# A change to a kernel

A Trainium2 kernel in raw Bass. Each change is traced through the code before it is run; then its result is given, and at the end why.

## The inputs

From the reference program:

~~~python
D_MODEL = 1024
BATCH = 1
SEQ = 1024
DEPTH = 1
DEC_BATCH = 8
DEC_SEQ = 1
PAST_LEN = 8192
PAGE_SIZE = 128
EPS = 1e-6
Q_BLOCK = 128
MLA_HEADS = 8
MLA_NOPE = 64
MLA_ROPE = 32
MLA_V = 64
Q_LORA = 256
KV_LORA = 128
ROPE_BASE = 10000.0
MLA_SCALE = (MLA_NOPE + MLA_ROPE) ** -0.5
DSA_HEADS = 8
DSA_HEAD_DIM = 64
DSA_SCALE = DSA_HEAD_DIM ** -0.5
IDX_HEADS = 8
IDX_DIM = 64
IDX_TOPK_MAX = 256
REL_BUCKETS = 32
REL_MAX_DIST = 128
N_EXPERTS = 64
TOP_K = 6
N_GROUPS = 8
TOPK_GROUPS = 4
D_EXPERT = 256
D_SHARED = 256
ROUTED_SCALE = 2.5
EXPERT_BLOCK = 128
MLA_OUT = MLA_HEADS * MLA_V
DSA_OUT = DSA_HEADS * DSA_HEAD_DIM
MIX_WIDTH = MLA_OUT + DSA_OUT
IN_SIZES = (Q_LORA, KV_LORA, MLA_ROPE, DSA_OUT, DSA_OUT, DSA_OUT, IDX_HEADS * IDX_DIM, IDX_DIM, IDX_HEADS)
D_IN = Q_LORA + KV_LORA + MLA_ROPE + 3 * DSA_OUT + IDX_HEADS * IDX_DIM + IDX_DIM + IDX_HEADS
kernel_name = 'hymba_mla_dsa_moe_adaln_step'
~~~

The reference program's inputs, by name, type and shape:

~~~text
x_prompt: float32 [1, 1024, 1024]
x_sample: float32 [8, 1, 1024]
cache_mla_latent: float32 [1, 640, 128, 128]
cache_mla_krope: float32 [1, 640, 128, 32]
cache_dsa_k: float32 [1, 640, 128, 8, 64]
cache_dsa_v: float32 [1, 640, 128, 8, 64]
cache_idx_k: float32 [1, 640, 128, 64]
page_table: int32 [8, 64]
c_prompt: float32 [1, 1024]
c_sample: float32 [8, 1024]
rel_bias: float32 [32, 8]
w_ada: float32 [1, 1024, 6144]
b_ada: float32 [1, 6144]
g_attn_norm: float32 [1, 1024]
w_in: float32 [1, 1024, 2536]
g_q_lora: float32 [1, 256]
w_q_up: float32 [1, 256, 768]
g_kv_lora: float32 [1, 128]
w_kv_up: float32 [1, 128, 1024]
g_mla_qn: float32 [1, 64]
g_mla_qr: float32 [1, 32]
g_mla_kn: float32 [1, 64]
g_mla_kr: float32 [1, 32]
g_dsa_q: float32 [1, 64]
g_dsa_k: float32 [1, 64]
w_out: float32 [1, 1024, 1024]
g_ffn_norm: float32 [1, 1024]
w_router: float32 [1, 1024, 64]
b_router: float32 [1, 64]
w_e_gu: float32 [1, 64, 1024, 512]
w_e_down: float32 [1, 64, 256, 1024]
w_s_gu: float32 [1, 1024, 512]
w_s_down: float32 [1, 256, 1024]
~~~

## The kernel

This version passes the check below. Parts that the changes do not touch are left out, as marked.

~~~python
import math
from contextlib import ExitStack
import numpy as np
import concourse.bass as bass
from concourse import mybir
F32 = mybir.dt.float32
I32 = mybir.dt.int32
U32 = mybir.dt.uint32
BF16 = mybir.dt.bfloat16
ALU = mybir.AluOpType
ACT = mybir.ActivationFunctionType
AX = mybir.AxisListType
RMAX = bass.bass_isa.ReduceOp.max
P = 128
D = 1024
KD = D // P
SEQ, NS, PAST, PAGE = 1024, 8, 8192, 128
NT = SEQ // P
NTOK = SEQ + NS
NPG = PAST // PAGE
EPS = 1e-6
H, NOPE, ROPE, VD = 8, 64, 32, 64
# ... lines 23 to 25 left out
DSA_SCALE = 64 ** -0.5
TOPK = 256
NB_REL = 32
NE, TK, NG, TKG, DE = 64, 6, 8, 4, 256
# ... lines 30 to 36 left out
NQ = -(-(NE + (NTOK * TK - NE) // GRP) // 4)
NQ += NQ % 2
NBLK = 2 * NQ
# ... lines 40 to 46 left out
def shape_constants():
# ... lines 48 to 62 left out
    c["fresh_neg"] = np.where(i % 64 == 63, 0.0, NEG)
    bucket = np.array([t5_bucket(255 - y) for y in range(384)])
    c["rel_onehot"] = (bucket[None, :] == i)
    thr = [min(x for x in range(0, 200) if t5_bucket(x) >= k) for k in range(1, NB_REL)]
# ... lines 67 to 80 stand in the diff
            ep[p, s, 2 * s + p // 8] = 1.0
    c["to_pair"] = ep.reshape(P, NS // 2 * NS)
    c["seq_of"] = (np.minimum(i // 8, 8) == np.arange(NS)[None, :])
    row = np.arange(P)
# ... lines 85 to 112 left out
def build(nc, T):
    root = ExitStack()
    with root:
        sem_cache = {}
        def sem(name):
            if name not in sem_cache:
                sem_cache[name] = nc.alloc_semaphore(name)
            return sem_cache[name]
        stage_name = [""]
        def alloc(ctx):
            def sb(name, shape, dt=F32):
                return ctx.enter_context(nc.sbuf_tensor(stage_name[0] + name, shape, dt))
            def ps(name, dt=F32):
                return ctx.enter_context(nc.psum_tensor(stage_name[0] + name, [P, 512], dt))
            return sb, ps
        sb, _ = alloc(root)
        K = sb("K", [P, CONST.shape[1]])
        G = {"K": K, "c": lambda k: K[:, CONST_AT[k][0]:CONST_AT[k][0] + CONST_AT[k][1]]}
# ... lines 131 to 136 left out
        G["loads"] = sb("loads", [1, 4 * NQ], I32)
        G["nblk"] = sb("nblk", [1, 2], I32)
        G["list"] = sb("list", [P, NBLK], I32)
        G["pages"] = sb("pages", [P, NS // 2], I32)
# ... lines 141 to 146 stand in the diff
            if st is stage_ada:
                weights_in = root.enter_context(ExitStack())
# ... lines 149 to 152 left out
            with ExitStack() as ctx:
                st(nc, T, G, sem, *alloc(ctx))
# ... lines 155 to 157 left out
            nc.clear_and_free_semaphores(list(sem_cache.values()))
            nc.all_engine_barrier()
            sem_cache.clear()
def serial(eng, s):
    n = [0]
    def link(ins):
        n[0] += 1
        ins.then_inc(s, 1)
        eng.wait_ge(s, n[0])
    return link
def stage_ada(nc, T, G, sem, sb, ps):
    K, c = G["K"], G["c"]
    NB3 = 6 * D // 2048
    NW = 3
    cs = sb("cs", [NC9, D])
    sc = sb("sc", [NC9, D])
# ... lines 174 to 181 left out
    s_k, s_c, s_w, s_b = sem("ada_const"), sem("ada_c"), [sem(f"ada_w{i}") for i in range(NW)], sem("ada_b")
    s_sc, s_cT, s_cTs, s_mm, s_mod, s_out, s_z = (sem("ada_" + n) for n in ("silu", "cT", "cTs", "mm", "mod", "out", "z"))
    s_tr, s_gt, s_v = sem("ada_tr"), sem("ada_gt"), sem("ada_v")
# ... lines 185 to 209 left out
        def _(act):
            act.wait_ge(s_c, 64)
            act.activation(sc[:, :], cs[:, :], ACT.Sigmoid).then_inc(s_sc, 1)
            act.wait_ge(s_w[(KD - 1) % NW], 16 * ((KD - 1) // NW + 1))
            for (a, b), s in zip(in_cols(), G["s_win"]):
                act.dma_start(G["Win"][:, :, a:b], T["w_in"][0, :, a:b].rearrange("(k p) n -> p k n", p=P)).then_inc(s, 16)
# ... lines 216 to 264 left out
def tiles():
    return [(t, P if t < NT else NS) for t in range(NT + 1)]
def token_rows(prompt, sample, t):
    return prompt[t * P:(t + 1) * P, :] if t < NT else sample
def stage_in(nc, T, G, sem, sb, ps):
    c = G["c"]
    NTT = NT + 1
    order = [0, 1, 2, 3, NT, 4, 5, 6, 7]
    R_ = [P if i < NT else NS for i in order]
# ... lines 274 to 279 left out
    st, epst = sb("st", [P, 4, NTT]), sb("epst", [P, 1])
# ... lines 281 to 296 left out
    pq, pk, pv = [ps("mq0"), ps("mq1")], ps("mk"), ps("mv")
    pA = pv
    cols = in_cols()
    s_ss, s_rs, s_xn, s_t, s_h, s_p, s_e, s_eps, s_b, s_w2, s_v = (
        sem("in_" + n) for n in ("ss", "rstd", "xn", "t", "h", "p", "evac", "eps", "b", "weights", "v"))
    s_x, s_wc, s_cs = sem("in_x"), G["s_win"], [sem("in_cs0"), sem("in_cs1")]
    s_o, s_qT, s_ckT, s_q, s_root, s_rooted, s_rows, s_tT, s_te, s_rd, s_vc = (
        sem("mx_" + n) for n in ("o", "qT", "ckT", "q", "root", "rooted", "rows", "tT", "te", "stored", "vm"))
# ... lines 305 to 534 left out
            def link(ins):
                go(ins)
                dve.wait_ge(s_v, done[0])
# ... lines 538 to 631 left out
    ctxw, sbw, _ = scoped(nc)
    with ctxw:
        W = sbw("W", [P, U.shape[1]], I32)
        ctx, sb1, ps1 = scoped(nc)
        with ctx:
            prompt_scores(nc, T, G, sem, sb1, ps1, U, W, FIRST, widths, at)
        ctx, sb1, ps1 = scoped(nc)
        with ctx:
            sample_mla(nc, T, G, sem, sb1, ps1, G["pagef"], W, thr, FIRST, widths, at)
    ctx, sb1, ps1 = scoped(nc)
# ... lines 642 to 654 left out
    rb, rb31, vb = sb("rb", [NB_REL, H]), sb("rb31", [NB_REL, H]), sb("vrel", [H, 384])
    pS = [[[ps(f"iS{i}{a}{b}") for b in range(2)] for a in range(2)] for i in range(2)]
    s_k, s_wi, s_q, s_s, s_r, s_a, s_v, s_rel, s_bd, s_bv, s_bo, s_bt = (
        sem("ix_" + n) for n in ("k", "wi", "q", "s", "relu", "acc", "v", "rel", "biasd", "biasv", "biaso", "biast"))
# ... lines 659 to 738 left out
def attend(nc, T, G, sem, sb, ps, U, thr, FIRST, widths, at):
    c = G["c"]
    bias = sb("bias", [P, H, 2 * P])
# ... lines 742 to 745 left out
    qd = [sb(f"qdt{i}", [P, 4, P]) for i in range(2)]
    open_row = sb("open_row", [P, SEQ])
    mb = [sb(f"mb{i}", [P, H, 2 * P]) for i in range(2)]
    S = [[sb(f"S{i}{a}", [P, SEQ]) for a in range(2)] for i in range(2)]
# ... lines 750 to 752 left out
    mx, sm, rs = sb("mx", [P, 2, 2]), sb("sm", [P, 2, 2]), sb("rs", [P, 2, 2])
    mxp = sb("mxp", [P, 2, 2, 4])
    eq, rank, ones = sb("eq", [P, SEQ]), sb("rank", [P, SEQ]), sb("onecol", [P, 1])
# ... lines 756 to 758 left out
    pO = [ps("aO0"), ps("aO1")]
    names = ("S", "nm", "P", "T", "evd", "eva", "O", "on", "row", "mb", "rs", "mx", "v", "fin", "bi")
    s_S, s_nm, s_P, s_T, s_evd, s_eva, s_O, s_on, s_row, s_mb, s_rs, s_mx, s_v, s_fin, s_bi = (sem("at_" + n) for n in names)
    s_q, s_out = [sem("at_q0"), sem("at_q1")], [sem("at_o0"), sem("at_o1")]
    pieces = [(0, 1), (1, 2), (2, 4), (4, 8)]
    s_kv, s_vv = ([sem(f"at_{n}{x}") for x in range(len(pieces))] for n in ("k", "v"))
# ... lines 765 to 782 left out
    with nc.Block() as block:
# ... lines 784 to 925 left out
        def _(dve):
# ... lines 927 to 975 left out
            def norm(n):
# ... lines 977 to 981 left out
                dve.tensor_tensor(O[i % 2][:, 4 * g + p, :], pO[n % 2][:, 0:P], RB[n % 2][:, :], ALU.mult).then_inc(s_on, 1)
# ... lines 983 to 995 left out
def scoped(nc):
    ctx = ExitStack()
    def sb(name, shape, dt=F32):
        return ctx.enter_context(nc.sbuf_tensor(name, shape, dt))
    def ps(name, w=512):
# ... lines 1001 to 1016 stand in the diff
    NG = NP2 * NQ
# ... lines 1018 to 1030 left out
    s_pg, s_q, s_idx, s_qt, s_qb, s_T, s_evd, s_eva, s_S, s_R, s_v, s_z, s_wx, s_wc, s_ws, s_sd = (
        sem("di_" + n) for n in ("pg", "q", "idx", "qt", "qb", "T", "evd", "eva", "S", "R", "v", "z", "wx", "wc", "ws", "sd"))
    s_k = [sem(f"di_k{i}") for i in range(NKI)]
    idx_rows = T["cache_idx_k"][0].rearrange("n (j s) d -> (n j) (s d)", j=NQ)
    fresh = T["o11"].rearrange("l b s d -> (l b s) d")
    with nc.Block() as block:
        @block.sync
        def _(sp):
            sp.dma_start(pages[:, :], T["page_table"].rearrange("(a b) p -> (b p) a", b=2), allow_slow_non_contiguous=True).then_inc(s_pg, 16)
            qi = T["p"][SEQ:NTOK, C_QI:C_QI + 512].rearrange("b (h d) -> b h d", h=H)
            for a in range(2):
                sp.dma_start(qr[:, :, a, :], qi).then_inc(s_q, 16)
            sp.dma_start(wf[:, :], T["wi"][SEQ:NTOK, :]).then_inc(s_q, 16)
            sp.dma_start(fk[:, :], fresh).then_inc(s_q, 16)
        @block.gpsimd
        def _(pool):
            pool.wait_ge(s_idx, 1)
            for g in range(NG):
                if g >= NKI:
                    pool.wait_ge(s_T, 4 * (g - NKI + 1))
                if g >= 4:
                    pool.wait_ge(s_k[(g - 4) % NKI], 16 * ((g - 4) // NKI + 1))
                pool.indirect_dma_start(out=KI[g % NKI][:, :, :].rearrange("p s d -> p (s d)"), out_offset=None, in_=idx_rows,
                                        in_offset=bass.IndirectOffsetOnAxis(ap=idx[:, g // NQ, g % NQ:g % NQ + 1], axis=0)).then_inc(s_k[g % NKI], 16)
# ... lines 1055 to 1170 left out
def sample_mla(nc, T, G, sem, sb, ps, pagef, W, thr, FIRST, widths, at):
# ... lines 1172 to 1177 left out
    NKR = 4
    KC = [sb(f"KC{i}", [P, 16, ROPE]) for i in range(NKR)]
    KF = [sb(f"KF{i}", [P, ROPE]) for i in range(2)]
    LT = [sb(f"LT{i}", [P, 512]) for i in range(3)]
# ... lines 1182 to 1200 left out
    tmp, orow = SQ_[0:64, 0, :], SQ_[0:NS, 1, :]
# ... lines 1202 to 1205 left out
    pO, pF, pD, pC = pN[:, 256:384], pN[:, 384:400], pN[:, 400:416], pN[:, 416:416 + NP2]
# ... lines 1207 to 1210 left out
     s_S, s_fin, s_mx, s_am, s_M, s_ex, s_pv, s_on, s_o2, s_tm, s_g, s_rr, s_ot, s_nc, s_or) = (sem("dm_" + n) for n in names)
    s_l = [sem(f"dm_l{j}") for j in range(8)]
    s_kr, s_f = [sem(f"dm_kr{j}") for j in range(NKR)], [sem("dm_f0"), sem("dm_f1")]
    NSEL = NT - FIRST
    SD = G["SD"]
# ... lines 1216 to 1218 left out
    ujunk, sjunk, wide = sb("ujunk", [P, SEQ], BF16), sb("sjunk", [P, NSL], BF16), sb("wide", [P, SEQ])
# ... lines 1220 to 1223 left out
    s_ct, s_nb, s_cv, s_sc, s_zr, s_zd = (sem("dm_" + n) for n in ("ct", "nb", "cv", "sc", "zr", "zd"))
# ... lines 1225 to 1266 left out
    with nc.Block() as block:
# ... lines 1268 to 1486 left out
        def _(dve):
# ... lines 1488 to 1638 left out
            for u, (pr, ch, k, cnt) in enumerate(uses):
                cg = 9 * pr + ch
                if k >= 0:
                    n = slots_in(cg)
                    for a in range(cnt):
# ... lines 1644 to 1646 left out
                        if kn in picks:
                            uses_ = tau // 3 + 1
                            lo = (n - 1) - tau
                            src = pK[kn % 3][:, 256 + base(tau):256 + base(tau) + 16 * uses_].rearrange("p (s w) -> p s w", w=16)
                            dve.tensor_copy(numc[cg % 2][:, lo:n:3, :], src).then_inc(s_nc, 1)
                        dve.tensor_reduce(ssqc[cg % 2][:, n - 1 - tau, :], SQ[kn % 4].rearrange("p (h d) -> p h d", h=H),
                                          AX.X, ALU.add).then_inc(s_red, 1)
# ... lines 1654 to 1667 left out
                    u_join()
            dve.wait_ge(s_o2, 1)
# ... lines 1670 to 1676 stand in the diff
    junk = sb("zj", [P, NP2, NSL], BF16)
    thr = G["thr"]
    cnt, need, pre = (sb("z" + n, [P, NP2]) for n in ("cnt", "need", "pre"))
    eq, rank, ones = sb("zeq", [P, NP2, NSL]), sb("zrank", [P, NP2, NSL]), sb("zones", [P, NSL])
# ... lines 1681 to 1684 left out
    key, row = sb("zkey", [P, NSL]), sb("zrow", [P, NSL])
    lst = sb("zlst", [32, NP2, 32])
# ... lines 1687 to 1693 stand in the diff
            def total(n, w):
                pe.wait_ge(s_c, n + 1)
                pe.matmul(pC[:, 0:NP2], c(w), cnt[:, :], start=True, stop=True).then_inc(s_p, 1)
# ... lines 1697 to 1699 left out
            for pr in range(NP2):
                pe.wait_ge(s_ab, pr + 1)
# ... lines 1702 to 1704 left out
                m.then_inc(s_l, 1)
            pe.wait_ge(s_i, 32)
            pe.transpose(pG[:, 0:16], ld[0][:, :], c("ident")[0:16, 0:16])
# ... lines 1708 to 1726 stand in the diff
            def count(op, by):
                for pr in range(NP2):
                    x = by if isinstance(by, float) else by[:, pr:pr + 1]
                    link(dve.tensor_scalar(junk[:, pr, :], SD[:, pr, :], x, 0.0, op, ALU.add, accum_out=cnt[:, pr:pr + 1]))
            link(dve.memset(ones[:, :], 1.0))
            count(ALU.is_gt, thr)
            dve.sem_inc(s_c, 1)
            dve.wait_ge(s_p, 1)
# ... lines 1735 to 1739 left out
            dve.sem_inc(s_c, 1)
            dve.wait_ge(s_p, 2)
# ... lines 1742 to 1764 left out
            for pr in range(NP2):
# ... lines 1766 to 1769 left out
                if pr >= 2:
                    dve.wait_ge(s_l, pr - 1)
# ... lines 1772 to 1779 left out
                dve.sem_inc(s_ab, 1)
            dve.wait_ge(s_l, NP2)
            dve.tensor_copy(lst[:, :, :].rearrange("p a b -> p (a b)"), pL[0:32, 0:NP2 * 32]).then_inc(s_lc, 1)
            dve.wait_ge(s_t, 1)
# ... lines 1784 to 1897 stand in the diff
    Wo = sb("Wo", [P, KD, D])
    Wr = sb("Wr", [P, KD, NE])
    mod = {n: (sb("r_" + n, [P, D]), sb("rs_" + n, [NS, D])) for n in ("ga", "sf", "cf")}
    gf = sb("gfr", [P, D])
    mi = sb("mi", [NS, D])
    xi = [sb(f"xi{i}", [P, D]) for i in range(2)]
    x1 = G["z"]
    h2 = [sb(f"h2{i}", [P, D]) for i in range(2)]
    mT = [sb(f"mT{i}", [P, KD, P]) for i in range(2)]
# ... lines 1907 to 1912 stand in the diff
    s_in, s_xi, s_st = [sem("ou_i0"), sem("ou_i1")], [sem("ou_xi0"), sem("ou_xi1")], [sem("ou_s0"), sem("ou_s1")]
    s_w = [sem("ou_w0"), sem("ou_w1")]
    xp, xs = T["x_prompt"][0], T["x_sample"].rearrange("b s d -> (b s) d")
    with nc.Block() as block:
        @block.sync
        def _(sp):
            def constants():
                for j, n in ((2, "ga"), (3, "sf"), (4, "cf")):
                    sp.dma_start(mod[n][0][:, :], T["mod"][NS:NC9, j * D:(j + 1) * D].to_broadcast([P, D])).then_inc(s_m, 16)
# ... lines 1922 to 1957 stand in the diff
            def out(t, R):
                if t < NT:
                    pe.wait_ge(s_in[t % 2], 16 * (t // 2 + 1))
                else:
                    pe.wait_ge(s_mte, 1)
                if t:
                    pe.wait_ge(s_x1, 2 * t)
                for n in range(2):
                    if t == 0:
                        pe.wait_ge(s_w[n], 16)
                    for k in range(KD):
                        m = pe.matmul(pY[n][0:R, :], mT[t % 2][:, k, 0:R], Wo[:, k, n * 512:(n + 1) * 512], start=(k == 0), stop=(k == KD - 1))
                    m.then_inc(s_y, 1)
            def route(t, R):
                pe.wait_ge(s_h, t + 1)
# ... lines 1973 to 1979 left out
                if t:
                    pe.wait_ge(s_lg, t)
# ... lines 1982 to 1991 stand in the diff
        @block.scalar
        def _(act):
            def mt():
                act.wait_ge(s_mt, 1)
# ... lines 1996 to 2001 stand in the diff
                        act.wait_ge(s_r, t)
                    act.activation(hT[:, 4 * n:4 * n + 4, 0:R], pT[n][:, :].rearrange("p (k r) -> p k r", k=4)[:, :, 0:R], ACT.Copy).then_inc(s_hte, 1)
            act.wait_ge(s_z, 1)
            for t, R in tiles():
# ... lines 2006 to 2011 left out
                    act.wait_ge(s_ss, t)
# ... lines 2013 to 2025 stand in the diff
                link(dve.scalar_tensor_tensor(out=A[a][0:R, :], in0=A[a][0:R, :], scalar=1.0, in1=gf[0:R, :], op0=ALU.add, op1=ALU.mult))
            for t, R in tiles():
                a = 0 if t < NT else 1
                if t >= 2:
                    dve.wait_ge(s_st[t % 2], 16 * (t // 2))
                    dve.wait_ge(s_ht, 2 * (t - 1))
                if t == NT:
                    link(dve.memset(h2[t % 2][:, :], 0.0))
# ... lines 2034 to 2039 stand in the diff
                if t:
                    dve.wait_ge(s_r, t)
                    dve.tensor_copy(lg[0:P, t - 1, :], pR[0:P, 0:NE]).then_inc(s_lg, 1)
                dve.wait_ge(s_rt, t + 1)
                link(dve.reciprocal(st[0:R, 2, t:t + 1], st[0:R, 1, t:t + 1]))
# ... lines 2045 to 2050 stand in the diff
    c, lg = G["c"], G["lg"]
    NTT = NT + 1
    sh = [P, NTT, NE]
    SC, BI, S1, S2, SEL, GT, SV = (sb("g" + n, sh) for n in ("SC", "BI", "S1", "S2", "SEL", "GT", "SV"))
    br, ones, tot, car, pre = sb("gbr", [P, NE]), sb("gone", [P, NE]), sb("gtot", sh), sb("gcar", sh), sb("gpre", sh)
    m1, m2, cn, gr = (sb("g" + n, [P, NTT, NG]) for n in ("m1", "m2", "cn", "gr"))
    pw, pe2 = sb("gpw", [P, NTT, NG, NG]), sb("gpe", [P, NTT, NG, NG])
    top, need, sums = sb("gtop", [P, NTT, 8]), sb("gneed", [P, NTT]), sb("gsum", [P, NTT])
    nb, nbi, be = sb("gnb", [P, NE]), sb("gnbi", [P, NE], I32), sb("gbe", [P, NE])
# ... lines 2060 to 2068 left out
    pB, pD, pE, pL = pZ[:, 0:64], pZ[:, 64:128], pZ[:, 128:256], pZ[:, 256:256 + NBLK]
    WG, WD = sb("hWG", [P, KD, 2 * DE]), sb("hWD", [P, 2, D])
    X, Y = [sb(f"hX{i}", [P, D]) for i in range(2)], [sb(f"hY{i}", [P, D]) for i in range(2)]
# ... lines 2072 to 2079 left out
    s_in, s_v, s_sg, s_sel, s_cnt, s_eb, s_AB, s_lt, s_m = (sem("gd_" + n) for n in names)
# ... lines 2081 to 2339 left out
        def _(sp):
            for v in range(4):
                sp.dma_start(G["loads"][0:1, v * NQ:(v + 1) * NQ], G["expert"][v:v + 1, 0:NQ]).then_inc(s_m, 16)
            sp.dma_start(G["nblk"][0:1, 0:1], G["expert"][4:5, 0:1]).then_inc(s_m, 16)
            sp.wait_ge(s_m, 80)
# ... lines 2345 to 2349 left out
    X = [sb(f"{pre}X{i}", [P, D]) for i in range(4)]
# ... lines 2351 to 2358 left out
    s_ix, s_xt, s_xe, s_gu, s_sg, s_a1, s_a, s_at, s_ate, s_y, s_ye, s_k = (sem(pre + n) for n in names)
    s_w, s_wd, s_x = ([sem(f"{pre}{n}{i}") for i in range(4)] for n in ("w", "wd", "x"))
    s_st = [sem(f"{pre}st{i}") for i in range(2)]
# ... lines 2362 to 2371 left out
        def _(sp):
            def weights(i, j):
                load = [sp.value_load(G["loads"][0:1, bass.ds(i * 2 + (v * NQ + j), 1)], min_val=0, max_val=2 * NE - 1) for v in range(4)]
                for v in range(4):
                    sp.wait_ge(s_gu, i * 4 + (2 * j + v // 2 + 3))
                    sp.dma_start(WG[v][:, :, :], T["w_e_gu"][0, bass.ds(load[v] % NE, 1)].rearrange("a (k p) n -> p (a k) n", p=P),
                                 cond=load[v] >= NE, bounds_check="skip_entire_dma").then_inc(s_w[v], 16)
                for v in range(4):
                    sp.wait_ge(s_y, i * 8 + (4 * j + 2 * (v // 2) + 5))
                    sp.dma_start(WD[v][:, :, :], T["w_e_down"][0, bass.ds(load[v] % NE, 1)].rearrange("a (k p) n -> p (a k) n", p=P),
                                 cond=load[v] >= NE, bounds_check="skip_entire_dma").then_inc(s_wd[v], 16)
            run(sp, weights)
        @block.gpsimd
        def _(pool):
            def gather(i, q):
                for u in range(2):
                    b = 2 * q + u
                    pool.wait_ge(s_xt, (i * 4 + b) * 2 + 1)
                    pool.tensor_copy(ix[b][:, :], G["list"][:, bass.ds(i * 4 + b, 1)]).then_inc(s_ix, 1)
                    pool.wait_ge(s_ix, i * 4 + b + 1)
                    pool.sem_inc(s_k, 1)
                    pool.indirect_dma_start(out=X[b][:, :], out_offset=None, in_=T["h2"],
                                            in_offset=bass.IndirectOffsetOnAxis(ap=ix[b][:, 0:1], axis=0)).then_inc(s_x[b], 16)
            run(pool, gather)
# ... lines 2396 to 2507 left out
        def _(sp):
            pairs = sp.value_load(G["nblk"][0:1, 0:1], min_val=1, max_val=NQ)
            for u in range(2):
                sp.wait_ge(s_st[u], pairs * 16 + 16)
            sp.sem_inc(s_z, 1)
# ... lines 2513 to 2522 left out
    s_m, s_v, s_w, s_p, s_t, s_a, s_z, s_o = (sem("cb_" + n) for n in ("m", "v", "w", "p", "t", "a", "z", "o"))
# ... lines 2524 to 2527 left out
        def _(sp):
            sp.dma_start(gf[:, :], T["mod"][NS:NC9, 5 * D:6 * D].to_broadcast([P, D])).then_inc(s_m, 16)
            sp.dma_start(gfs[:, :], T["mod"][0:NS, 5 * D:6 * D]).then_inc(s_m, 16)
            for t, R in tiles():
                sp.wait_ge(s_z, t + 1)
                sp.dma_start(token_rows(y_p, y_s, t), z[0:R, t, :]).then_inc(s_o, 16)
            sp.wait_ge(s_o, 16 * (NT + 1))
        @block.gpsimd
        def _(pool):
            for t, R in tiles():
                if t >= NE_:
                    pool.wait_ge(s_p, t - NE_ + 1)
                    pool.wait_ge(s_a, t - NE_ + 1)
                for k in list(range(NV, TK)) + list(range(NV)):
                    pool.indirect_dma_start(out=E[t % NE_][0:R, k, :], out_offset=None, in_=T["yblk"],
                                            in_offset=bass.IndirectOffsetOnAxis(ap=G["slot"][0:R, t, k:k + 1], axis=0)
                                            ).then_inc((s_ev if k < NV else s_ep)[t % NE_], 16)
        @block.scalar
        def _(act):
            for t, R in tiles():
                if t >= 2:
                    act.wait_ge(s_p, t - 1)
                for k in range(NV, TK):
                    a = act.activation(W[t % 2][0:R, k - NV, 0:R], c("ident")[0:R, 0:R], ACT.Copy, scale=G["gate"][0:R, t, k:k + 1])
                a.then_inc(s_w, 1)
        @block.tensor
        def _(pe):
            for t, R in tiles():
                pe.wait_ge(s_w, t + 1)
                pe.wait_ge(s_ep[t % NE_], 16 * (TK - NV) * (t // NE_ + 1))
                if t >= 2:
                    pe.wait_ge(s_t, t - 1)
                for n in range(2):
                    for k in range(NV, TK):
                        m = pe.matmul(pS[t % 2][n][0:R, :], W[t % 2][0:R, k - NV, 0:R], E[t % NE_][0:R, k, n * 512:(n + 1) * 512],
                                      start=(k == NV), stop=(k == TK - 1))
                m.then_inc(s_p, 1)
# ... lines 2565 to 2598 left out
    arrays, T = {}, {}
# ... lines 2600 to 2602 left out
        T[name] = nc.dram_tensor(f"in_{name}", a.shape, mybir.dt.from_np(a.dtype), kind="ExternalInput").ap()
# ... lines 2604 to 2608 left out
        T[name] = nc.dram_tensor(f"s_{name}", shape, F32).ap()
# ... lines 2610 to 2614 left out
~~~

## The check

Each version is built for the chip and then run in the instruction-level simulator with its race detector on. The run must end, and the outputs must be finite and agree with the reference within bounds. A version can fail by a data race, a semaphore race, a deadlock, NaN or inf, wrong values, a read of memory that it has not written, or a refusal by the build. The simulator fills memory that was never written with NaN and refuses most reads of bytes that still belong to an earlier tile.

## Change 1, to the kernel above

~~~diff
--- before.py
+++ after.py
@@ -67,14 +67,16 @@
     c["rel_from"] = np.array(thr)[None, :] + np.zeros((P, 1))
     c["row8"] = np.where(i == NS, 1.0, 0.0) + np.zeros((1, P))
     hb = np.zeros((P, H, 64))
-    for p in range(64):
+    for p in range(P):
         hb[p, p % 8] = 1.0
     c["own_head"] = hb.reshape(P, 512)
-    es = np.zeros((P, NS, NS))
-    for p in range(16):
-        for s in range(NS):
-            es[p, s, s] = p < 8
-    c["to_row"] = es.reshape(P, NS * NS)
+    es = np.zeros((P, 2, NS))
+    for p in range(P):
+        for s in range(2):
+            es[p, s, 4 * s + p // 32] = p % 32 < 8
+    c["to_row"] = es.reshape(P, 2 * NS)
+    c["col7"] = np.zeros((P, 15))
+    c["col7"][:, 7] = 1.0
     ep = np.zeros((P, NS // 2, NS))
     for p in range(16):
         for s in range(NS // 2):
@@ -141,6 +143,7 @@
         G["pagef"] = sb("pagef", [P, NS // 2])
         G["SD"] = sb("SD", [P, NS // 2, PAGE + 1])
         G["thr"] = sb("sthr", [P, NS // 2])
+        G["gpos"], G["grow"] = sb("gpos", [P, 16]), sb("grow", [P, 16], I32)
         for st in (stage_ada, stage_in, stage_index, stage_prompt, stage_sample, stage_out, stage_dispatch, stage_routed,
                    stage_combine):
             stage_name[0] = st.__name__[6:] + "_"
@@ -1001,16 +1004,7 @@
         return ctx.enter_context(nc.psum_tensor(name, [P, w], F32))
     return ctx, sb, ps
 def stage_sample(nc, T, G, sem, sb, ps):
-    pagef, SD = G["pagef"], G["SD"]
-    gpos, grow = sb("gpos", [P, 16]), sb("grow", [P, 16], I32)
-    qb, kb, vb = sb("qb", [P, NS, 512]), sb("kb", [P, NS, 512]), sb("vb", [P, NS, 512])
-    rel = sb("rel", [P, NB_REL, H])
-    ctx, sb1, ps1 = scoped(nc)
-    with ctx:
-        sample_select(nc, T, G, sem, sb1, ps1, pagef, SD, gpos, grow, qb, kb, vb, rel)
-    ctx, sb1, ps1 = scoped(nc)
-    with ctx:
-        sample_dsa(nc, T, G, sem, sb1, ps1, gpos, grow, qb, kb, vb, rel)
+    sample_select(nc, T, G, sem, sb, ps, G["pagef"], G["SD"], G["gpos"], G["grow"])
 def stage_index(nc, T, G, sem, sb, ps):
     c, pages, pagef, SD = G["c"], G["pages"], G["pagef"], G["SD"]
     NP2, NQ, NKI = NS // 2, 4, 8
@@ -1670,7 +1664,7 @@
             dve.tensor_tensor(tmp, pK[0][0:64, 0:512], c("own_head")[0:64, :], ALU.mult).then_inc(s_tm, 1)
             dve.wait_ge(s_o2, 2)
             dve.tensor_copy(orow, pK[1][0:NS, 0:512]).then_inc(s_or, 1)
-def sample_select(nc, T, G, sem, sb, ps, pagef, SD, gpos, grow, qb, kb, vb, rel):
+def sample_select(nc, T, G, sem, sb, ps, pagef, SD, gpos, grow):
     c = G["c"]
     NP2, NSL = NS // 2, PAGE + 1
     NPOOL = T["cache_idx_k"].shape[1]
@@ -1687,7 +1681,7 @@
     ld = [sb("zld0", [16, P]), sb("zld1", [16, P])]
     gr = sb("zgr", [P, 16])
     pC, pL, pG = ps("zC"), ps("zL"), ps("zG")
-    s_b, s_v, s_c, s_p, s_ab, s_l, s_lc, s_o, s_i, s_t = (sem("dz_" + n) for n in ("b", "v", "c", "p", "ab", "l", "lc", "o", "i", "t"))
+    s_v, s_c, s_p, s_ab, s_l, s_lc, s_o, s_i, s_t = (sem("dz_" + n) for n in ("v", "c", "p", "ab", "l", "lc", "o", "i", "t"))
     with nc.Block() as block:
         @block.tensor
         def _(pe):
@@ -1708,19 +1702,12 @@
             pe.transpose(pG[:, 16:32], ld[1][:, :], c("ident")[0:16, 0:16]).then_inc(s_t, 1)
         @block.sync
         def _(sp):
-            kf, vf = T["o9"].rearrange("l b s h d -> (l b s) (h d)"), T["o10"].rearrange("l b s h d -> (l b s) (h d)")
-            for src, dst in ((T["qd"][SEQ:NTOK, :], qb), (kf, kb), (vf, vb)):
-                for b in range(NS):
-                    sp.dma_start(dst[:, b, :], src[b:b + 1, :].to_broadcast([P, 512])).then_inc(s_b, 16)
-            sp.dma_start(rel[:, :, :].rearrange("p k h -> p (k h)"),
-                         T["rel_bias"].rearrange("(o k) h -> o (k h)", o=1).to_broadcast([P, NB_REL * H])).then_inc(s_b, 16)
             sp.wait_ge(s_lc, 1)
             for a, n in enumerate(("dpos", "drow")):
                 sp.dma_start(T[n].rearrange("n a b -> a n b"), lst[:, :, 16 * a:16 * a + 16]).then_inc(s_o, 16)
             sp.wait_ge(s_o, 32)
             for a, n in enumerate(("dpos", "drow")):
                 sp.dma_start(ld[a][:, :], T[n].rearrange("n (s h a) b -> (n s h) (a b)", s=2, h=2)).then_inc(s_i, 16)
-            sp.wait_ge(s_b, 16 * 25)
         @block.vector
         def _(dve):
             link = serial(dve, s_v)
@@ -1784,114 +1771,6 @@
             link(dve.tensor_copy(gpos[:, :], pG[:, 0:16]))
             link(dve.tensor_scalar(gr[:, :], pG[:, 16:32], float(NPOOL * PAGE - 1), None, ALU.min))
             link(dve.tensor_copy(grow[:, :], gr[:, :]))
-def sample_dsa(nc, T, G, sem, sb, ps, gpos, grow, qb, kb, vb, rel):
-    c = G["c"]
-    KS, VS = sb("KS", [P, 16, 512]), sb("VS", [P, 16, 512])
-    rd = sb("rdd", [P, NB_REL - 1, H])
-    M = sb("yM", [P, 16, NB_REL - 1])
-    M2 = sb("yM2", [P, 16, NB_REL - 1])
-    dist, isf, notf = sb("dist", [P, 16]), sb("isf", [P, 16]), sb("notf", [P, 16])
-    S, sf = sb("yS", [P, 16, H]), sb("sf", [P, NS, H])
-    PN, PF = sb("PN", [P, 16, H]), sb("PF", [P, 16, H])
-    mx, mh = sb("ymx", [P, 16, H]), sb("ymh", [P, NS, H])
-    prod = [sb("prod0", [P, 512]), sb("prod1", [P, 512])]
-    tmp = [sb("ytmp0", [H, 512]), sb("ytmp1", [H, 512])]
-    den = sb("yden", [H, NS])
-    orow = sb("yorow", [NS, 512])
-    pO, pD, pR = [ps("yO0"), ps("yO1")], ps("yD"), ps("yR")
-    s_vv, s_v, s_m, s_M, s_p, s_e, s_o, s_n, s_r, s_c, s_st, s_dn = (
-        sem("dy_" + n) for n in ("vv", "v", "m", "M", "p", "e", "o", "n", "r", "c", "st", "dn"))
-    s_k1 = [sem(f"dy_k{j}") for j in range(16)]
-    k_rows = T["cache_dsa_k"][0].rearrange("n s h d -> (n s) (h d)")
-    v_rows = T["cache_dsa_v"][0].rearrange("n s h d -> (n s) (h d)")
-    with nc.Block() as block:
-        @block.sync
-        def _(sp):
-            sp.wait_ge(s_c, 1)
-            sp.dma_start(T["omix"][SEQ:NTOK, 512:1024], orow[:, :]).then_inc(s_st, 16)
-            sp.wait_ge(s_st, 16)
-        @block.gpsimd
-        def _(pool):
-            for j in range(16):
-                pool.indirect_dma_start(out=KS[:, j, :], out_offset=None, in_=k_rows,
-                                        in_offset=bass.IndirectOffsetOnAxis(ap=grow[:, j:j + 1], axis=0)).then_inc(s_k1[j], 16)
-            for j in range(16):
-                pool.indirect_dma_start(out=VS[:, j, :], out_offset=None, in_=v_rows,
-                                        in_offset=bass.IndirectOffsetOnAxis(ap=grow[:, j:j + 1], axis=0)).then_inc(s_vv, 16)
-            pool.wait_ge(s_m, 1)
-            pool.partition_all_reduce(mx[:, :, :].rearrange("p j h -> p (j h)"), S[:, :, :].rearrange("p j h -> p (j h)"), P, RMAX).then_inc(s_M, 1)
-        @block.scalar
-        def _(act):
-            act.wait_ge(s_m, 2)
-            act.activation(S[:, :, :], S[:, :, :], ACT.Exp).then_inc(s_e, 1)
-        @block.vector
-        def _(dve):
-            link = serial(dve, s_v)
-            link(dve.tensor_scalar(dist[:, :], gpos[:, :], -1.0, float(PAST), ALU.mult, ALU.add))
-            link(dve.tensor_scalar(isf[:, :], gpos[:, :], float(PAST), None, ALU.is_equal))
-            link(dve.tensor_scalar(notf[:, :], isf[:, :], -1.0, 1.0, ALU.mult, ALU.add))
-            link(dve.tensor_tensor(rd[:, :, :], rel[:, 1:NB_REL, :], rel[:, 0:NB_REL - 1, :], ALU.subtract))
-            n = NB_REL - 1
-            link(dve.tensor_tensor(M[:, :, :], dist[:, :].unsqueeze(2).to_broadcast([P, 16, n]),
-                                   c("rel_from").unsqueeze(1).to_broadcast([P, 16, n]), ALU.is_ge))
-            for h in range(H):
-                link(dve.tensor_tensor(M2[:, :, :], M[:, :, :], rd[:, :, h].unsqueeze(1).to_broadcast([P, 16, n]), ALU.mult))
-                link(dve.tensor_reduce(mx[:, :, h], M2[:, :, :], AX.X, ALU.add))
-            link(dve.tensor_tensor(mx[:, :, :], mx[:, :, :], rel[:, 0, :].unsqueeze(1).to_broadcast([P, 16, H]), ALU.add))
-            for b in range(NS):
-                link(dve.tensor_tensor(prod[0][:, :], kb[:, b, :], qb[:, b, :], ALU.mult))
-                link(dve.tensor_reduce(sf[:, b, :], prod[0][:, :].rearrange("p (h d) -> p h d", h=H), AX.X, ALU.add))
-            for j in range(16):
-                dve.wait_ge(s_k1[j], 16)
-                link(dve.tensor_tensor(prod[j % 2][:, :], KS[:, j, :], qb[:, j // 2, :], ALU.mult))
-                link(dve.tensor_reduce(S[:, j, :], prod[j % 2][:, :].rearrange("p (h d) -> p h d", h=H), AX.X, ALU.add))
-                link(dve.tensor_scalar(S[:, j, :], S[:, j, :], notf[:, j:j + 1], None, ALU.mult))
-                link(dve.scalar_tensor_tensor(out=S[:, j, :], in0=sf[:, j // 2, :], scalar=isf[:, j:j + 1], in1=S[:, j, :],
-                                              op0=ALU.mult, op1=ALU.add))
-            link(dve.scalar_tensor_tensor(out=S[:, :, :], in0=S[:, :, :], scalar=DSA_SCALE, in1=mx[:, :, :], op0=ALU.mult, op1=ALU.add))
-            dve.sem_inc(s_m, 1)
-            dve.wait_ge(s_M, 1)
-            m4 = mx[:, :, :].rearrange("p (b a) h -> p b a h", a=2)
-            link(dve.tensor_tensor(mh[:, :, :], m4[:, :, 0, :], m4[:, :, 1, :], ALU.max))
-            s4 = S[:, :, :].rearrange("p (b a) h -> p b a h", a=2)
-            link(dve.tensor_tensor(s4, s4, mh[:, :, :].unsqueeze(2).to_broadcast([P, NS, 2, H]), ALU.subtract))
-            dve.sem_inc(s_m, 1)
-            dve.wait_ge(s_e, 1)
-            link(dve.tensor_tensor(PN[:, :, :], S[:, :, :], notf[:, :].unsqueeze(2).to_broadcast([P, 16, H]), ALU.mult))
-            link(dve.tensor_tensor(PF[:, :, :], S[:, :, :], isf[:, :].unsqueeze(2).to_broadcast([P, 16, H]), ALU.mult))
-            dve.sem_inc(s_p, 1)
-            dve.wait_ge(s_dn, 1)
-            link(dve.reciprocal(den[:, :], pD[0:H, 0:NS]))
-            for b in range(NS):
-                dve.wait_ge(s_o, b + 1)
-                if b >= 2:
-                    dve.wait_ge(s_r, b - 1)
-                dve.scalar_tensor_tensor(out=tmp[b % 2][:, :], in0=pO[b % 2][0:H, :], scalar=den[:, b:b + 1], in1=c("own_head")[0:H, :],
-                                         op0=ALU.mult, op1=ALU.mult).then_inc(s_n, 1)
-            dve.wait_ge(s_r, NS)
-            dve.tensor_copy(orow[:, :], pR[0:NS, :]).then_inc(s_c, 1)
-        @block.tensor
-        def _(pe):
-            pe.wait_ge(s_p, 1)
-            for b in range(NS):
-                for a in range(2):
-                    m = pe.matmul(pD[0:H, b:b + 1], S[:, 2 * b + a, :], c("ones")[:, 0:1], start=(a == 0), stop=(a == 1))
-            m.then_inc(s_dn, 1)
-            pe.wait_ge(s_vv, 256)
-            def fold(b):
-                pe.wait_ge(s_n, b + 1)
-                pe.matmul(pR[0:NS, :], c("to_row")[0:H, b * NS:(b + 1) * NS], tmp[b % 2][:, :], start=(b == 0), stop=(b == NS - 1)).then_inc(s_r, 1)
-            for b in range(NS):
-                if b >= 2:
-                    pe.wait_ge(s_n, b - 1)
-                for a in range(2):
-                    j = 2 * b + a
-                    pe.matmul(pO[b % 2][0:H, :], PN[:, j, :], VS[:, j, :], start=(a == 0), stop=False)
-                    m = pe.matmul(pO[b % 2][0:H, :], PF[:, j, :], vb[:, b, :], start=False, stop=(a == 1))
-                m.then_inc(s_o, 1)
-                if b:
-                    fold(b - 1)
-            fold(NS - 1)
 TOKP = (NT + 1) * P
 def stage_out(nc, T, G, sem, sb, ps):
     c = G["c"]
@@ -1907,6 +1786,25 @@
     hT = sb("hT", [P, KD, P])
     junk, st, epst = sb("ojunk", [P, D]), sb("ost", [P, 3, NT + 1]), sb("oeps", [P, 1])
     lg = G["lg"]
+    gpos, grow = G["gpos"], G["grow"]
+    KS = [sb(f"yK{i}", [P, 512]) for i in range(4)]
+    VS = [sb(f"yV{i}", [P, 512]) for i in range(8)]
+    qb = [sb(f"yq{i}", [P, 512]) for i in range(4)]
+    q8, k8, v8 = (sb(n, [NS, 512]) for n in ("yq8", "yk8", "yv8"))
+    rel, rd = sb("yrel", [P, NB_REL, H]), sb("yrd", [P, NB_REL - 1, H])
+    M, M2 = (sb(n, [P, 16, NB_REL - 1]) for n in ("yM", "yM2"))
+    isf, notf, dist = (sb("y" + n, [P, 16]) for n in ("isf", "notf", "dist"))
+    S, bias, top, X = sb("yS", [P, 16, H]), sb("ybias", [P, 16, H]), sb("ytop", [P, NS, H]), sb("yX", [P, 16, 2 * H])
+    PN = sb("yPN", [P, 16, 32])
+    sfr, sfd = sb("ysfr", [NS, H]), sb("ysfd", [NS, NS, H])
+    tmp = [sb("ytmp0", [P, 512]), sb("ytmp1", [P, 512])]
+    rden = sb("yrden", [NS, H])
+    pO, pF = ps("yO"), ps("yF")
+    s_y8, s_rel, s_q, s_k, s_vg = sem("dy_rows"), sem("dy_rel"), sem("dy_q"), [sem(f"dy_k{j}") for j in range(16)], [sem("dy_v0"), sem("dy_v1")]
+    s_sf, s_sfp, s_sj, s_sc, s_top, s_sub, s_exp, s_p, s_pv, s_tmp, s_den, s_fold, s_mid = (
+        sem("dy_" + n) for n in ("sf", "sfp", "sj", "sc", "top", "sub", "exp", "p", "pv", "tmp", "den", "fold", "mid"))
+    k_rows = T["cache_dsa_k"][0].rearrange("n s h d -> (n s) (h d)")
+    v_rows = T["cache_dsa_v"][0].rearrange("n s h d -> (n s) (h d)")
     pT, pM, pY, pR = [ps(f"oT{i}") for i in range(2)], ps("oM"), [ps("oY0"), ps("oY1")], ps("oR")
     names = ("m", "mt", "mte", "y", "x1", "ss", "rt", "h", "ht", "hte", "r", "lg", "v", "z", "mi")
     s_m, s_mt, s_mte, s_y, s_x1, s_ss, s_rt, s_h, s_ht, s_hte, s_r, s_lg, s_v, s_z, s_mi = (sem("ou_" + n) for n in names)
@@ -1922,36 +1820,66 @@
                     sp.dma_start(mod[n][1][:, :], T["mod"][0:NS, j * D:(j + 1) * D]).then_inc(s_m, 16)
                 sp.dma_start(gf[:, :], T["g_ffn_norm"].to_broadcast([P, D])).then_inc(s_m, 16)
                 sp.dma_start(Wr[:, :, :], T["w_router"][0].rearrange("(k p) n -> p k n", p=P)).then_inc(s_m, 16)
+            def query(b):
+                if b >= 4:
+                    sp.wait_ge(s_sj, 2 * (b - 4) + 2)
+                sp.dma_start(qb[b % 4][:, :], T["qd"][SEQ + b:SEQ + b + 1, :].to_broadcast([P, 512])).then_inc(s_q, 16)
+            def fresh_rows():
+                sp.dma_start(rel[:, :, :].rearrange("p k h -> p (k h)"),
+                             T["rel_bias"].rearrange("(o k) h -> o (k h)", o=1).to_broadcast([P, NB_REL * H])).then_inc(s_rel, 16)
+                sp.dma_start(q8[:, :], T["qd"][SEQ:NTOK, :]).then_inc(s_y8, 16)
+                sp.dma_start(k8[:, :], T["o9"].rearrange("l b s h d -> (l b s) (h d)")).then_inc(s_y8, 16)
+                sp.dma_start(v8[:, :], T["o10"].rearrange("l b s h d -> (l b s) (h d)")).then_inc(s_y8, 16)
             for t, R in tiles():
                 if t >= 2 and t < NT:
                     sp.wait_ge(s_y, 2 * (t - 1))
                 if t < NT:
                     sp.dma_start(mT[t % 2][:, :, :], T["mixT"][:, t * P:(t + 1) * P].rearrange("(k p) s -> p k s", p=P)).then_inc(s_in[t % 2], 16)
                 if t == 0:
-                    sp.dma_start(mi[:, :], T["omix"][SEQ:NTOK, :]).then_inc(s_mi, 16)
+                    fresh_rows()
+                    sp.dma_start(mi[:, 0:512], T["omix"][SEQ:NTOK, 0:512]).then_inc(s_mi, 16)
                     for n in range(2):
                         sp.dma_start(Wo[:, :, n * 512:(n + 1) * 512], T["w_out"][0, :, n * 512:(n + 1) * 512]
                                      .rearrange("(k p) n -> p k n", p=P)).then_inc(s_w[n], 16)
                 if t >= 2:
                     sp.wait_ge(s_x1, 2 * (t - 1))
                 sp.dma_start(xi[t % 2][0:R, :], token_rows(xp, xs, t)).then_inc(s_xi[t % 2], 16)
-                if t == 1:
+                if t == 0:
+                    query(0)
+                elif t == 1:
                     constants()
+                    for b in range(1, 4):
+                        query(b)
+                elif t in (2, 3):
+                    query(2 * t)
+                    query(2 * t + 1)
         @block.gpsimd
         def _(pool):
-            for t, R in tiles():
-                pool.wait_ge(s_h, t + 1)
-                if t == NT:
-                    R2 = P
-                else:
-                    R2 = R
-                pool.dma_start(T["h2"][t * P:t * P + R2, :], h2[t % 2][0:R2, :]).then_inc(s_st[t % 2], 16)
-            pool.wait_ge(s_st[0], 16 * 5)
-            pool.wait_ge(s_st[1], 16 * 4)
+            def key(j):
+                if j >= 4:
+                    pool.wait_ge(s_sj, j - 3)
+                pool.indirect_dma_start(out=KS[j % 4][:, :], out_offset=None, in_=k_rows,
+                                        in_offset=bass.IndirectOffsetOnAxis(ap=grow[:, j:j + 1], axis=0)).then_inc(s_k[j], 16)
+            def value(j):
+                pool.indirect_dma_start(out=VS[j % 8][:, :], out_offset=None, in_=v_rows,
+                                        in_offset=bass.IndirectOffsetOnAxis(ap=grow[:, j:j + 1], axis=0)).then_inc(s_vg[j // 8], 16)
+            for j in range(4):
+                key(j)
+            pool.wait_ge(s_w[1], 16)
+            for j in range(8):
+                value(j)
+            for j in range(4, 16):
+                key(j)
+            pool.wait_ge(s_sc, 1)
+            pool.partition_all_reduce(bias[:, :, :].rearrange("p j h -> p (j h)"), S[:, :, :].rearrange("p j h -> p (j h)"), P, RMAX).then_inc(s_top, 1)
+            pool.wait_ge(s_pv, 1)
+            for j in range(8, 16):
+                value(j)
         @block.tensor
         def _(pe):
             def turn_sample():
                 pe.wait_ge(s_mi, 16)
+                pe.wait_ge(s_mid, 1)
                 for k in range(KD):
                     m = pe.transpose(pM[:, k * NS:(k + 1) * NS], mi[:, k * P:(k + 1) * P], c("ident")[0:NS, 0:NS])
                 m.then_inc(s_mt, 1)
@@ -1982,10 +1910,40 @@
                 for k in range(KD):
                     m = pe.matmul(pR[0:R, 0:NE], hT[:, k, 0:R], Wr[:, k, :], start=(k == 0), stop=(k == KD - 1))
                 m.then_inc(s_r, 1)
+            def fresh_scores():
+                pe.wait_ge(s_sf, 1)
+                pe.matmul(pM[:, 64:128], c("ones")[0:NS, :], sfd[:, :, :].rearrange("b s h -> b (s h)"), start=True, stop=True).then_inc(s_sfp, 1)
+            def values(i):
+                if i == 0:
+                    pe.wait_ge(s_p, 1)
+                    for j in range(16):
+                        m = pe.matmul(pM[0:NS, 128:128 + 2 * H], c("col7")[:, 7 - j // 2:15 - j // 2], X[:, j, :], start=(j == 0), stop=(j == 15))
+                    m.then_inc(s_den, 1)
+                else:
+                    pe.wait_ge(s_tmp, 1)
+                pe.wait_ge(s_vg[i], 128)
+                for a in range(2):
+                    for g in range(4):
+                        j = 2 * (4 * i + g) + a
+                        m = pe.matmul(pO[32 * g:32 * g + 32, :], PN[:, j, :], VS[j % 8][:, :], start=(a == 0), stop=(a == 1))
+                m.then_inc(s_pv, 1)
+            def fold():
+                pe.wait_ge(s_tmp, 2)
+                for i in range(2):
+                    m = pe.matmul(pF[0:NS, :], c("to_row")[:, i * NS:(i + 1) * NS], tmp[i][:, :], start=(i == 0), stop=(i == 1))
+                m.then_inc(s_fold, 1)
             for t, R in tiles():
+                out(t, R)
                 if t == 1:
+                    fresh_scores()
+                if t == 4:
+                    values(0)
+                if t == 5:
+                    values(1)
+                if t == 6:
+                    fold()
+                if t == 7:
                     turn_sample()
-                out(t, R)
                 if t:
                     route(*tiles()[t - 1])
             route(*tiles()[NT])
@@ -1996,6 +1954,9 @@
                 act.wait_ge(s_y, 2 * (NT - 1))
                 act.activation(mT[NT % 2][:, :, 0:NS], pM[:, 0:KD * NS].rearrange("p (k r) -> p k r", k=KD), ACT.Copy).then_inc(s_mte, 1)
             def ht(t, R):
+                act.wait_ge(s_h, t + 1)
+                R2 = P if t == NT else R
+                act.dma_start(T["h2"][t * P:t * P + R2, :], h2[t % 2][0:R2, :]).then_inc(s_st[t % 2], 16)
                 for n in range(2):
                     act.wait_ge(s_ht, 2 * t + n + 1)
                     if t:
@@ -2013,13 +1974,78 @@
                 act.activation(junk[0:R, :], x1[0:R, t, :], ACT.Square, accum_out=st[0:R, 0, t:t + 1]).then_inc(s_ss, 1)
                 act.wait_ge(s_ss, t + 1)
                 act.activation(st[0:R, 1, t:t + 1], st[0:R, 0, t:t + 1], ACT.Sqrt, scale=1.0 / D, bias=epst[0:R, 0:1]).then_inc(s_rt, 1)
+                if t == 3:
+                    act.wait_ge(s_sub, 1)
+                    act.activation(X[:, :, 0:H], S[:, :, :], ACT.Exp).then_inc(s_exp, 1)
             ht(*tiles()[NT])
+            act.wait_ge(s_st[0], 16 * 5)
+            act.wait_ge(s_st[1], 16 * 4)
         @block.vector
         def _(dve):
             link = serial(dve, s_v)
             link(dve.memset(epst[:, :], EPS))
             dve.sem_inc(s_z, 1)
             link(dve.memset(lg[:, :, :], 0.0))
+            def wide(x):
+                return x[:, :].unsqueeze(2).to_broadcast([P, 16, H])
+            def relative_bias():
+                n = NB_REL - 1
+                link(dve.memset(PN[:, :, :], 0.0))
+                link(dve.tensor_scalar(dist[:, :], gpos[:, :], -1.0, float(PAST), ALU.mult, ALU.add))
+                link(dve.tensor_scalar(isf[:, :], gpos[:, :], float(PAST), None, ALU.is_equal))
+                link(dve.tensor_scalar(notf[:, :], isf[:, :], -1.0, 1.0, ALU.mult, ALU.add))
+                link(dve.tensor_tensor(M[:, :, :], dist[:, :].unsqueeze(2).to_broadcast([P, 16, n]),
+                                       c("rel_from").unsqueeze(1).to_broadcast([P, 16, n]), ALU.is_ge))
+                dve.wait_ge(s_rel, 16)
+                link(dve.tensor_tensor(rd[:, :, :], rel[:, 1:NB_REL, :], rel[:, 0:NB_REL - 1, :], ALU.subtract))
+                for h in range(H):
+                    link(dve.tensor_tensor(M2[:, :, :], M[:, :, :], rd[:, :, h].unsqueeze(1).to_broadcast([P, 16, n]), ALU.mult))
+                    link(dve.tensor_reduce(bias[:, :, h], M2[:, :, :], AX.X, ALU.add))
+                link(dve.tensor_tensor(bias[:, :, :], bias[:, :, :], rel[:, 0, :].unsqueeze(1).to_broadcast([P, 16, H]), ALU.add))
+                dve.wait_ge(s_y8, 48)
+                link(dve.tensor_tensor(q8[:, :], q8[:, :], k8[:, :], ALU.mult))
+                link(dve.tensor_reduce(sfr[:, :], q8[:, :].rearrange("b (h d) -> b h d", h=H), AX.X, ALU.add))
+                dve.tensor_tensor(sfd[:, :, :], sfr[:, :].unsqueeze(1).to_broadcast([NS, NS, H]),
+                                  c("ident")[0:NS, 0:NS].unsqueeze(2).to_broadcast([NS, NS, H]), ALU.mult).then_inc(s_sf, 1)
+            def scores(a, b):
+                for j in range(a, b):
+                    dve.wait_ge(s_k[j], 16)
+                    dve.wait_ge(s_q, 16 * (j // 2 + 1))
+                    link(dve.tensor_tensor(KS[j % 4][:, :], KS[j % 4][:, :], qb[j // 2 % 4][:, :], ALU.mult))
+                    dve.tensor_reduce(S[:, j, :], KS[j % 4][:, :].rearrange("p (h d) -> p h d", h=H), AX.X, ALU.add).then_inc(s_sj, 1)
+            def finish_scores():
+                dve.wait_ge(s_sj, 16)
+                link(dve.tensor_tensor(S[:, :, :], S[:, :, :], wide(notf), ALU.mult))
+                dve.wait_ge(s_sfp, 1)
+                f = pM[:, 64:128].rearrange("p (b h) -> p b h", b=NS).unsqueeze(2).to_broadcast([P, NS, 2, H])
+                link(dve.tensor_tensor(X[:, :, H:2 * H].rearrange("p (b a) h -> p b a h", a=2), f,
+                                       isf[:, :].rearrange("p (b a) -> p b a", a=2).unsqueeze(3).to_broadcast([P, NS, 2, H]), ALU.mult))
+                link(dve.tensor_tensor(S[:, :, :], S[:, :, :], X[:, :, H:2 * H], ALU.add))
+                dve.scalar_tensor_tensor(out=S[:, :, :], in0=S[:, :, :], scalar=DSA_SCALE, in1=bias[:, :, :],
+                                         op0=ALU.mult, op1=ALU.add).then_inc(s_sc, 1)
+            def subtract_top():
+                dve.wait_ge(s_top, 1)
+                m4 = bias[:, :, :].rearrange("p (b a) h -> p b a h", a=2)
+                link(dve.tensor_tensor(top[:, :, :], m4[:, :, 0, :], m4[:, :, 1, :], ALU.max))
+                s4 = S[:, :, :].rearrange("p (b a) h -> p b a h", a=2)
+                dve.tensor_tensor(s4, s4, top[:, :, :].unsqueeze(2).to_broadcast([P, NS, 2, H]), ALU.subtract).then_inc(s_sub, 1)
+            def split():
+                dve.wait_ge(s_exp, 1)
+                link(dve.tensor_tensor(PN[:, :, 0:H], X[:, :, 0:H], wide(notf), ALU.mult))
+                dve.tensor_tensor(X[:, :, H:2 * H], X[:, :, 0:H], wide(isf), ALU.mult).then_inc(s_p, 1)
+            def own(i):
+                dve.wait_ge(s_pv, i + 1)
+                dve.tensor_tensor(tmp[i][:, :], pO[:, :], c("own_head"), ALU.mult).then_inc(s_tmp, 1)
+            def sample_rows():
+                r = lambda x: x.rearrange("b (h d) -> b h d", h=H)
+                dve.wait_ge(s_den, 1)
+                link(dve.reciprocal(rden[:, :], pM[0:NS, 128:128 + H]))
+                link(dve.tensor_tensor(r(v8[:, :]), r(v8[:, :]), pM[0:NS, 128 + H:128 + 2 * H].unsqueeze(2).to_broadcast([NS, H, 64]), ALU.mult))
+                dve.wait_ge(s_fold, 1)
+                link(dve.tensor_tensor(v8[:, :], v8[:, :], pF[0:NS, :], ALU.add))
+                dve.tensor_tensor(r(mi[:, 512:1024]), r(v8[:, :]), rden[:, :].unsqueeze(2).to_broadcast([NS, H, 64]), ALU.mult).then_inc(s_mid, 1)
+            relative_bias()
+            scores(0, 2)
             dve.wait_ge(s_m, 128)
             A = mod["cf"]
             for a, R in ((0, P), (1, NS)):
@@ -2034,6 +2060,11 @@
                 dve.wait_ge(s_xi[t % 2], 16 * (t // 2 + 1))
                 for n in range(2):
                     sl = slice(n * 512, (n + 1) * 512)
+                    if n == 1:
+                        if t < 3:
+                            scores(5 * t + 2, 5 * t + 4)
+                        elif t == 3:
+                            subtract_top()
                     dve.wait_ge(s_y, 2 * t + n + 1)
                     link(dve.tensor_tensor(x1[0:R, t, sl], pY[n][0:R, :], mod["ga"][a][0:R, sl], ALU.mult))
                     dve.tensor_tensor(x1[0:R, t, sl], x1[0:R, t, sl], xi[t % 2][0:R, sl], ALU.add).then_inc(s_x1, 1)
@@ -2045,6 +2076,18 @@
                 link(dve.scalar_tensor_tensor(out=h2[t % 2][0:R, :], in0=x1[0:R, t, :], scalar=st[0:R, 2, t:t + 1], in1=A[a][0:R, :],
                                               op0=ALU.mult, op1=ALU.mult))
                 dve.tensor_tensor(h2[t % 2][0:R, :], h2[t % 2][0:R, :], mod["sf"][a][0:R, :], ALU.add).then_inc(s_h, 1)
+                if t < 3:
+                    scores(5 * t + 4, min(16, 5 * t + 7))
+                if t == 2:
+                    finish_scores()
+                elif t == 3:
+                    split()
+                elif t == 4:
+                    own(0)
+                elif t == 5:
+                    own(1)
+                elif t == 6:
+                    sample_rows()
             dve.wait_ge(s_r, NT + 1)
             dve.tensor_copy(lg[0:NS, NT, :], pR[0:NS, 0:NE]).then_inc(s_lg, 1)
 def stage_dispatch(nc, T, G, sem, sb, ps):
~~~

### Trace

1. Hunks in order.
- Constants: `own_head` covers 128 rows, `to_row` shrinks to 2*NS columns, `col7` is new.
- Root: `gpos` and `grow` become root tensors.
- `stage_sample` keeps only `sample_select`; its broadcast loads and `s_b` go. `sample_dsa` is deleted.
- `stage_out` allocates: K/V/query slots (4, 8, 4), `q8/k8/v8`, `S`, `bias`, `X`, `PN`, `tmp`, banks `pO` and `pF`, and the `dy_*` semaphores.
- `stage_out` sync: `query(b)` and `fresh_rows`.
- Pool: gathers and the all-reduce.
- PE: `fresh_scores`, `values`, `fold`, and a moved `turn_sample`.
- ACT: the `h2` stores and one Exp.
- DVE: scores, split, own and `sample_rows`.

2. Constants. `values(i)` writes `pO[32 * g:32 * g + 32, :]` for b = 4i+g. Row 32g+h times `own_head` keeps head h, since (32g+h)%8 = h. Rows 8..31 of each quadrant multiply PN columns 8..31, which `memset(PN, 0.0)` sets to zero. `to_row` at i sends rows with p%32<8 to column 4i+p//32, which is b. `col7[:, 7-b:15-b]` has its one at index b, so the denominators land in row b. The algebra holds.

3. Space. PSUM holds pT 2, pM 1, pY 2, pR 1, pO 1 and pF 1, which is 8 banks and exactly full. SBUF growth is about 53 KiB, but the widths of `K` and of other root tensors are left out, so the total cannot be formed.

4. PSUM sharing. pM carries 64:128 (fresh scores), 128:144 (denominators) and 0:64 (transposes). DVE reads 64:128 in `finish_scores`; the next PE write to pM waits `s_p`, which `split` raises later. DVE reads 128:144 in `sample_rows`; `turn_sample` waits `s_mid`, incremented after those reads. In `values`, the four groups open together in pO sit in four different quadrants, and the Trainium skill (PSUM) makes `has_written` clearing a matter of bank × quadrant, so no group clears another. `values(1)` waits `s_tmp >= 1` before it overwrites pO. No bank conflict appears.

5. Key slots. `key(j)` for j=4 waits `s_sj >= 1`, meaning the reduce of j=0 has finished with KS[0]. For j=15 it waits 12, which covers j=11. Each gather has its own semaphore, `s_k[j]`. Value slots: gathers 0..7 all count on `s_vg[0]` and PE waits 128, the full total. Gathers 8..15 are issued after `s_pv >= 1` and the wait is again 128. Both counts are total and therefore sound.

6. Fresh rows. `s_y8` takes three DMAs and is waited at 48; `s_rel` takes one and is waited at 16. `s_m` takes 6+1+1 = 8 DMAs against 128. `mi[:, 0:512]` comes by DMA and 512:1024 from DVE before `s_mid`; `turn_sample` waits for both.

7. Queries, by hand. SP at t=0 issues `query(0)` with +16 on `s_q`. At t=1, after `constants()`, it runs `for b in range(1, 4): query(b)`. For b<4 the body has no wait, so queries 1, 2 and 3 are issued back to back, all `.then_inc(s_q, 16)`. The DVE side is `dve.wait_ge(s_q, 16 * (j // 2 + 1))`: j=0 and 1 wait 16, j=2 and 3 wait 32, j=4 and 5 wait 48, j=6 waits 64.

8. Can the wait for 32 be met by something other than query 1? After `query(0)` the value is 16. The other 16 units may come from any engine completions of queries 1, 2 and 3. The Trainium skill (DMA) states that completion is not FIFO per issuing engine, and that two DMAs in flight on one semaphore can let the wait pass before the earlier one has fully landed. Does anything order queries 2 and 3 after the wait at 32? Before query 2, SP has no wait on `s_q` or `s_sj`; the first is in `query(4)`, `s_sj >= 2`. No line closes this one. `scores(2, 4)` can read `qb[1]` partly unwritten.

9. The same holds later: `query(4)` needs only `s_sj >= 2`, which DVE reaches after j=1 with `s_q >= 16`, so query 4 may join queries 1..3 in flight. Intermediate thresholds 32, 48 and 64 are all ambiguous. By contrast, the Wo halves issued back to back use separate `s_w[n]`, and mT loads use `s_in[t % 2]` with a reuse wait.

10. Query slot reuse: `query(4)` writes qb[0] after `s_sj >= 2`, when j=0 and 1 have been read. `query(7)` waits 8, which covers j=6 and 7. Overwriting is guarded; only the arrival side is open.

11. Deadlock. DVE needs query 4 at j=8 in t=1. SP at t=2 waits `s_y >= 2` and `s_x1 >= 2`, both from t=0, then `s_sj` 2 and 4, reached already. DVE needs query 6 at j=12 in t=2; SP at t=3 waits `s_y >= 4` and `s_x1 >= 4`, both from t=1, then `s_sj` 6 and 8. `finish_scores` needs `s_sfp`, raised at PE t=1. `subtract_top` in t=3 needs `s_top`; Pool waits `s_sc` from the end of t=2. `split` needs the Exp, which ACT issues in t=3 after its Sqrt.

12. PE `values(0)` at t=4 waits `s_p` from DVE's end of t=3, whose `s_r >= 3` was served at PE t=3. `values(1)` at t=5 waits `own(0)`; `fold` at t=6 waits `own(1)`; `turn_sample` at t=7 waits `s_mid` from the end of DVE t=6. The place where ACT calls `mt()` is left out. If it is at t=7, or at t=8 ahead of `ht`, it is satisfiable, since the `s_mt` it waits for comes from `turn_sample` at PE t=7.

13. ACT stores: `ht` waits `s_h >= t+1` before reading `h2[t % 2]`, and DVE rewrites that slot after `s_st[t % 2]` reaches 16*(t//2). Stores t and t+2 share a semaphore, but h2 of t+2 is computed only after the store of t is complete, so they are never in flight together. This is the ordering that `s_q` lacks.

14. Operands. `finish_scores` reads one PSUM input (`f`) with three free dims; `sample_rows` instructions take at most one PSUM input each; Pool touches only SBUF. `gpos` and `grow` are written in `sample_select` before the stage ends, under root tensors. The width of `ones` is unseen, but `[:, 0:1]` of it was sliced earlier, which suggests it is wider than one.

15. Weighing. The arithmetic, slots and wait graph hold as far as printed. The open fault is the DVE wait `s_q >= 32` (then 48 and 64), which increments of several unordered DMAs can meet. It exists on every schedule, since SP issues 1..3 without any wait, and a race detector should report the semaphore before the possible data race on `qb[1]`. The forecast is a semaphore race. The residual chance of passing lies in the detector treating transfers of one SP queue as ordered.

Verdict before the run: it fails with a semaphore race (chance of passing: 17 in 100).

### Result

The version failed with a semaphore race.

~~~text
SemaphoreRace: DVE (I-19953) waits for semaphore $107 dy_q >= 16, which can be met by SP (I-19211) (incremented it to 16) and also by SP (I-19224) (incremented it to 64): on hardware the wait may pass after either.
~~~

## Trying a fix

Steps 7 to 9 found it. The message's `dy_q >= 16` is the wait for `query(0)`; nothing holds back `query(3)`, whose increment reaches 64. One semaphore per `qb` slot replaces `s_q`, guarded by the existing `s_sj` wait, so that each in-flight row has its own count.

~~~diff
--- before.py
+++ after.py
@@ -1801,5 +1801,6 @@
     rden = sb("yrden", [NS, H])
     pO, pF = ps("yO"), ps("yF")
-    s_y8, s_rel, s_q, s_k, s_vg = sem("dy_rows"), sem("dy_rel"), sem("dy_q"), [sem(f"dy_k{j}") for j in range(16)], [sem("dy_v0"), sem("dy_v1")]
+    s_y8, s_rel, s_k, s_vg = sem("dy_rows"), sem("dy_rel"), [sem(f"dy_k{j}") for j in range(16)], [sem("dy_v0"), sem("dy_v1")]
+    s_q = [sem(f"dy_q{i}") for i in range(4)]
     s_sf, s_sfp, s_sj, s_sc, s_top, s_sub, s_exp, s_p, s_pv, s_tmp, s_den, s_fold, s_mid = (
         sem("dy_" + n) for n in ("sf", "sfp", "sj", "sc", "top", "sub", "exp", "p", "pv", "tmp", "den", "fold", "mid"))
@@ -1824,5 +1825,5 @@
                 if b >= 4:
                     sp.wait_ge(s_sj, 2 * (b - 4) + 2)
-                sp.dma_start(qb[b % 4][:, :], T["qd"][SEQ + b:SEQ + b + 1, :].to_broadcast([P, 512])).then_inc(s_q, 16)
+                sp.dma_start(qb[b % 4][:, :], T["qd"][SEQ + b:SEQ + b + 1, :].to_broadcast([P, 512])).then_inc(s_q[b % 4], 16)
             def fresh_rows():
                 sp.dma_start(rel[:, :, :].rearrange("p k h -> p (k h)"),
@@ -2011,5 +2012,5 @@
                 for j in range(a, b):
                     dve.wait_ge(s_k[j], 16)
-                    dve.wait_ge(s_q, 16 * (j // 2 + 1))
+                    dve.wait_ge(s_q[j // 2 % 4], 16 * (j // 8 + 1))
                     link(dve.tensor_tensor(KS[j % 4][:, :], KS[j % 4][:, :], qb[j // 2 % 4][:, :], ALU.mult))
                     dve.tensor_reduce(S[:, j, :], KS[j % 4][:, :].rearrange("p (h d) -> p h d", h=H), AX.X, ALU.add).then_inc(s_sj, 1)
~~~

Each `s_q[b % 4]` counts rows b and b+4 only. Row b+4 is issued after `s_sj >= 2 * b + 2`, which DVE reaches after both waits for row b, so no later increment can meet them. The thresholds are 16 for j below 8, then 32. Three more semaphores are needed. The remaining risks are a second fault that the first one hid, for instance in the sharing of `pM` or `pO`, and the left-out place of `mt()`. Chance of passing: 83 in 100.

The patched version passed the check.

The pass confirms that one semaphore per `qb` slot removes the race, and that neither `pM`, `pO` nor the place of `mt()`, a risk the forecast put on left-out lines, fails the check; the patched version was not run on a chip. It cures the fault, adds no wait and keeps all four slots in flight. The cost is three semaphores. The printed lines show no other place to mend.

## Why change 1 failed

The Trainium skill's DMA page decides it: completion is not FIFO per issuing engine, so a partial count identifies no load while later loads on the same semaphore, ordered neither after that wait nor after the increments that the wait counts, may be in flight. Before the change every broadcast row had its own place, and SP waited `s_b` for its full total, `16 * 25`, before the stage ended. On a chip, completions of queries 1 to 3 could fill the first threshold while part of `qb[0]` is unwritten; the page reports stale partitions from this pattern.

The trace in hindsight. Steps 7 and 8 decided it: one `s_q`, no SP wait between the first loads, partial counts waited for.

Step 8 is false in "After `query(0)` the value is 16". SP issues queries 1 to 3 without any wait for that load, so queries 0 to 3 can all be in flight and the count can reach 16 from their mixed increments. Step 15 therefore starts one threshold late with "the DVE wait `s_q >= 32` (then 48 and 64)": `qb[0]` is exposed as well as `qb[1]`.

Step 9 is false in "`query(4)` needs only `s_sj >= 2`". At t=2 SP first waits `s_x1 >= 2`, as step 11 says, and DVE raises that after `scores(2, 4)`, so `s_q >= 32` has been waited for by then. Query 4 can still join queries 1 to 3 in flight, because only 32 of the 64 units of queries 0 to 3 have been waited for, and those 32 may be mixed.

The first result settles step 15's doubt about queue order for this wait: the checker does not treat the increments of the queries on `s_q`, all issued on the SP queue, as ordered. Steps 3, 12 and 14 leaned on unseen widths or on the unseen call of `mt()`. The patched version leaves those places unchanged and passed, so the check finds no second fault there.

To carry over. When a change streams several DMA loads into rotating slots on one counting semaphore, check from the very first threshold whether any later load is ordered neither after that wait nor after the increments that the wait counts; if so, a partial count does not identify a load.
